# Hybrid attention layer with adaptive normalisation, gating and an output projection

A Trainium2 kernel in Tile, and a series of changes to it. Each change is traced through the code, then its result is given.

The kernel modulates and RMS-normalises a 512-token input held transposed in eight [128, 512] tiles `xT[k]`, projects it, runs attention branches and writes a gated output with the residual added. In the opening phase ACT squares each tile, DVE adds the squares, PE sums them over partitions into `pr`, and `rx` becomes the per-token inverse root. A SiLU row of the condition vector drives the modulation: `mod_pe` handles the first two channel blocks on PE, and `mod_rows` takes others on DVE with the broadcast copy `scrow`. `first_proj` then accumulates high and low halves of the modulated input and the weights in four `pj_q` banks and two `pj_kv` banks, while `fillers` are matmuls whose products are thrown away. Data dependencies between engines are tracked by the framework, and `in_order` adds edges that keep each engine's instructions of the opening phase in code order.

## The inputs

The reference program's inputs, by name, type and shape:

~~~text
x: float32 [1, 512, 1024]
c: float32 [1, 1024]
w_ada: float32 [1, 1024, 3072]
b_ada: float32 [1, 3072]
norm_gain: float32 [1, 1024]
w_in: float32 [1, 1024, 3096]
b_nsa_gate: float32 [1, 24]
q_gain_a: float32 [1, 64]
k_gain_a: float32 [1, 64]
sinks: float32 [1, 8]
q_gain_b: float32 [1, 64]
k_gain_cmp: float32 [1, 64]
k_gain_sel: float32 [1, 64]
k_gain_win: float32 [1, 64]
cmp_pos_k: float32 [1, 32, 64]
cmp_pos_v: float32 [1, 32, 64]
w_cmp_k1: float32 [1, 2048, 256]
w_cmp_k2: float32 [1, 256, 64]
w_cmp_v1: float32 [1, 2048, 256]
w_cmp_v2: float32 [1, 256, 64]
w_out: float32 [1, 1024, 1024]
rel_bias: float32 [32, 16]
~~~

## The kernel

This version passes the check below. Parts that the changes do not touch are left out, as marked.

~~~python
from contextlib import ExitStack, contextmanager
import numpy as np
import concourse.bass as bass
import concourse.tile as tile
from concourse import mybir
from concourse._compat import with_exitstack
F32 = mybir.dt.float32
F32R = mybir.dt.float32r
I32 = mybir.dt.int32
BF16 = mybir.dt.bfloat16
AF = mybir.ActivationFunctionType
OP = mybir.AluOpType
AX = mybir.AxisListType
PSUM = bass.MemoryType.PSUM
DRAM = bass.MemoryType.DRAM
S, D, HD, NB = 512, 1024, 64, 4
EPS = 1e-6
BIG = 1e30
MAGIC, NEWTON = 0x5F1FFFF9, (0.703952253, 2.38924456)
BUCKET_STARTS = [0, 1, 2, 3, 4, 5, 6, 7, 8, 9, 10, 11, 12, 13, 14, 15, 16, 19, 21, 24, 27, 31, 35, 40,
                 46, 52, 59, 67, 77, 87, 99, 113]
LINE = 640
GW = 280
AHEAD = 6
NT2 = 46
WAIT_L, WAIT_M = 4, (0, 4)
PER_A, PER_B = 3.6, (3.5, 1.6, 7)
NEAR = 256
ND = (9, (0, 0, 0, 0, 0, 1, 1, 0), 2)
NR = 4
LW = 4
PE_MODS = 2
TAIL = """
# ... lines 34 to 40 left out
def rev(ap):
    dims = [list(e) for e in ap.ap]
    step, n = dims[-1]
    dims[-1] = [-step, n]
    return bass.AP(tensor=ap.tensor, offset=ap.offset + step * (n - 1), ap=dims)
class Stream:
    def __init__(self, gen):
        self.gen, self.done, self.debt = gen, False, 0.0
    def adv(self, us):
        self.debt += us
        while not self.done and self.debt > 0:
            try:
                self.debt -= next(self.gen)
            except StopIteration:
                self.done = True
    def drain(self):
        self.adv(1e9)
@contextmanager
def in_order(tc, after=(), only=None):
    traced = tc.nc.cur_bb.bb.instructions
    n = len(traced)
    last = dict(after)
    yield last
    info = mybir.DependencyInfo(mybir.DependencyClass.NoSync, mybir.DependencyReason.DATA)
    for i in tc.nc.cur_bb.bb.instructions[n:]:
        if only and i.engine not in only:
            continue
        if i.engine in last:
            tc.add_manual_dep(i, last[i.engine].name, info, reason="in_order")
        last[i.engine] = i
@with_exitstack
def hybrid_layer_kernel(ctx, tc, A, out):
    nc = tc.nc
    PE, DVE, ACT, POOL, SP = nc.tensor, nc.vector, nc.scalar, nc.gpsimd, nc.sync
    dram = ctx.enter_context(tc.tile_pool(name="dram", bufs=1, space=DRAM))
    con = ctx.enter_context(tc.tile_pool(name="con", bufs=1))
    t2 = ctx.enter_context(tc.tile_pool(name="t2", bufs=NT2))
    rawp = ctx.enter_context(tc.tile_pool(name="rawp", bufs=5))
    pw = ctx.enter_context(tc.tile_pool(name="pw", bufs=4))
    pwo = ctx.enter_context(tc.tile_pool(name="pwo", bufs=8))
    ot = ctx.enter_context(tc.tile_pool(name="ot", bufs=4))
    sm = ctx.enter_context(tc.tile_pool(name="sm", bufs=2))
    def T2(dt, name):
        return t2.tile([128, S], dt, name=name, tag="t2")
    def rsqrt(v, n, name="n_y"):
        y = sm.tile([128, n], F32, name=name)
        t = sm.tile([128, n], F32, name="n_t")
        DVE.tensor_scalar(y.bitcast(I32), v.bitcast(I32), -0.5, float(MAGIC), op0=OP.mult, op1=OP.add)
        DVE.tensor_tensor(t, y, y, op=OP.mult)
        DVE.scalar_tensor_tensor(t, t, -0.375 * NEWTON[0], v, op0=OP.mult, op1=OP.mult)
        DVE.scalar_tensor_tensor(y, t, 0.375 * NEWTON[0] * NEWTON[1], y, op0=OP.add, op1=OP.mult)
        DVE.tensor_tensor(t, y, y, op=OP.mult)
        DVE.scalar_tensor_tensor(t, t, 64.0 / 9.0, v, op0=OP.mult, op1=OP.mult)
        DVE.scalar_tensor_tensor(t, t, -10.0 / 3.0, t, op0=OP.add, op1=OP.mult)
        DVE.scalar_tensor_tensor(y, t, 5.0, y, op0=OP.add, op1=OP.mult)
        return y
    cT = con.tile([128, 8], F32, name="cT")
    first = con.tile([128, 160], F32, name="first")
    prm, ident = first[:, 0:32], first[:, 32:160]
    rest = con.tile([128, 1223], F32, name="rest")
    sml, anti = rest[:, 0:416], rest[:, 416:544]
    pos = rest[:, 544:576].rearrange("p (a b) -> p a b", a=2)
# ... lines 103 to 107 left out
    ones = con.tile([128, 1], F32, name="ones")
    DVE.memset(ones, 1.0)
    ones_sq = con.tile([128, 128], F32, name="ones_sq")
    POOL.memset(ones_sq, 1.0)
    hh = [T2(F32R, f"hh{k}") for k in range(8)]
    hl = [T2(F32R, f"hl{k}") for k in range(8)]
    scrow = con.tile([128, D], F32, name="scrow")
    gate = con.tile([128, 8], F32, name="gate")
    line_d = dram.tile([2, 8, LINE], F32, name="line_d")
    kg = con.tile([128, HD], F32, name="kg")
    kgain = con.tile([128, 3], F32, name="kgain")
    nsink = con.tile([128, 8], F32, name="nsink")
    sc_col = con.tile([128, 8], F32, name="sc_col")
    prm1 = con.tile([128, 8], F32, name="prm1")
    prmg = con.tile([128, 16], F32, name="prmg")
    va = con.tile([128, NB, 128], F32, name="va")
    va_step = con.tile([128, NB - 1, 128], F32, name="va_step")
    vs = con.tile([128, NB, 128], F32, name="vs")
    vw = con.tile([128, NB, 128], F32, name="vw")
    gsig = con.tile([128, NB, 24], F32, name="gsig")
    grev = con.tile([128, NB, 24], F32, name="grev")
# ... lines 129 to 133 left out
    def load_next():
        if pending:
            g, h = pending.pop(0)
            t = rawp.tile([128, 4, GW], F32, name="raw")
            if g[:4] == "gate":
                raws[g, h] = t.rearrange("p a b -> p (a b)")[:, 0:D]
            elif g in OUT:
                raws[g, h] = t.rearrange("p a b -> p (a b)")[:, 0:D]
            else:
                raws[g, h] = t[:, :, 0:A["w_" + g].shape[3]]
            SP.dma_start(raws[g, h], A["w_" + g][h])
    COL = ("kv_cmp", "z_a0", "z_a1", "z_b0", "z_b1", "o0")
    OUT = ("o1", "o2", "o3")
# ... lines 147 to 150 left out
    def split(g, p):
        if g in COL:
            src = raws[g, p % 2][:, :, 128 * (p // 2):128 * (p // 2) + 128]
        else:
            src = raws[g, p // 2][:, 2 * (p % 2):2 * (p % 2) + 2, :]
        sh = [src.shape[1], src.shape[2]]
        view = lambda t: t[:, 0:sh[0] * sh[1]].rearrange("p (k n) -> p k n", k=sh[0])
        wh = view(pw.tile([128, 2 * GW], F32R, name="wh"))
        wl = view(pw.tile([128, 2 * GW], F32R, name="wl"))
        ACT.activation(wh, src, AF.Copy)
        DVE.tensor_tensor(wl, src, wh.bitcast(F32), op=OP.subtract)
        pieces[g, p] = (wh, wl)
        if p == 3 or (p == (2 if g in COL else 1)):
            load_next()
    def split_to(g, p, ahead):
        while split_done[0] < min(len(split_list), split_pos[g, p] + ahead + 1):
            n, q = split_list[split_done[0]]
            if not all((n, h) in raws for h in ((0, 1) if n in COL else (q // 2,))):
                break
            split(n, q)
            split_done[0] += 1
    st = ExitStack()
    stp = st.enter_context(tc.tile_pool(name="stp", bufs=1))
    ps_pj = ctx.enter_context(tc.tile_pool(name="ps_pj", bufs=2, space=PSUM))
    spb = st.enter_context(tc.tile_pool(name="spb", bufs=1, space=PSUM))
    xTp = stp.tile([128, 8, S], F32, name="xTp")
    xT = [xTp[:, k] for k in range(8)]
    ada, wst = {}, {}
    ada_ring = stp.tile([128, NR, 2 * D], F32, name="ada_ring")
    wst_ring = stp.tile([128, NR, 768], F32, name="wst_ring")
    def load_ada(k):
        t = ada_ring[:, k % NR]
        if k < PE_MODS:
            ada[k] = t.rearrange("p (a b c) -> p a b c", a=8, b=2)
            parts = t.rearrange("p (a b) -> p a b", a=4)
            n = k + 1
            for e in range(0, 4, n):
                SP.dma_start(parts[:, e:e + n], A["w_ada_cols"][k, e:e + n].rearrange("a p n -> p a n"))
        else:
            ada[k] = t.rearrange("p (a b) -> p a b", a=2)
            for e in range(2):
                SP.dma_start(ada[k][:, e], A["w_ada_rows"][k - PE_MODS][:, e])
    def load_wst(k):
        wst[k] = wst_ring[:, k % NR]
        SP.dma_start(wst[k], A["w_qkv_a"][k])
    scz = con.tile([128, 8, 32], F32, name="scz")
    macc = {}
    AB = con.tile([128, 8, 2], F32, name="AB")
    def mod_rows(k, es=(0, 1)):
        for e in es:
            factor, start = ((0.5, prm[:, k:k + 1]), (prmg[:, 8 + k:9 + k], prmg[:, k:k + 1]))[e]
            DVE.tensor_tensor_reduce(out=ada[k][:, e], in0=ada[k][:, e], in1=scrow, scale=factor, scalar=start,
                                     op0=OP.mult, op1=OP.add, accum_out=AB[:, k, 1 - e:2 - e])
    def mod_pe(k, between=lambda: None):
        pm = ps_pj.tile([128, 512], F32, name="pj")[:, 0:256]
        for j in range(8):
            c = j % 4
            if j == 4:
                between()
            PE.matmul(pm[32 * c:32 * c + 32, :], scz[:, j, :], ada[k][:, j].rearrange("p a b -> p (a b)"),
                      start=j < 4, stop=j >= 4, skip_group_check=True)
        macc[k] = stp.tile([128, 2, 128], F32, name="macc0", bufs=2)
        ACT.activation(macc[k].rearrange("p a b -> p (a b)"), pm, AF.Copy)
    pj_q = [spb.tile([128, 512], F32, name=f"sq{tb}") for tb in range(4)]
    pj_kv = [spb.tile([128, 2, 256], F32, name=f"skv{p}") for p in range(2)]
    line_raw = rawp.tile([128, 4, GW], F32, name="raw").rearrange("p a b -> p (a b)")
# ... lines 217 to 219 left out
    ws_ring = [[stp.tile([128, 768], F32R, name=f"sw{n}{e}") for e in "hl"] for n in range(3)]
    pcs = {}
    def mod_col(k):
        pc = pcs[k] = ps_pj.tile([128, 512], F32, name="pj")
        for s in range(2):
            PE.matmul(pc[:, s:s + 1], macc[k][:, s, :], ones, start=True, stop=True)
    def mod_ab(k):
        pc = pcs.pop(k)
        DVE.tensor_tensor(AB[:, k, 1:2], pc[:, 0:1], prm[:, k:k + 1], op=OP.add)
        DVE.scalar_tensor_tensor(AB[:, k, 0:1], pc[:, 1:2], prm1[:, k:k + 1], prm[:, 24 + k:25 + k],
                                 op0=OP.add, op1=OP.mult)
    def weights_high(k):
        ws[k] = ws_ring[k % 3]
        ACT.activation(ws[k][0], wst[k], AF.Copy)
    def weights_low(k):
        DVE.tensor_tensor(ws[k][1], wst[k], ws[k][0].bitcast(F32), op=OP.subtract)
    def scaled(k, by, parts=(slice(0, S),)):
        y[k] = xT[k]
        for c in parts:
            DVE.tensor_tensor(y[k][:, c], xT[k][:, c], by[:, c], op=OP.mult)
    def h_high(k, parts=(slice(0, S),)):
        hf[k] = T2(F32, "hf")
        for t in (hh[k], hf[k]):
            for c in parts:
                ACT.activation(t[:, c], y[k][:, c], AF.Identity, bias=AB[:, k, 1:2], scale=AB[:, k, 0:1])
    def h_low(k):
        DVE.tensor_tensor(hl[k], hf[k], hh[k].bitcast(F32), op=OP.subtract)
    def first_proj(k, n, tbs=range(NB)):
        h, w = ((hh[k], ws[k][0]), (hh[k], ws[k][1]), (hl[k], ws[k][0]))[n]
        f, l = k == 0 and n == 0, k == 7 and n == 2
        for tb in tbs:
            lt = h[:, tb * 128:(tb + 1) * 128]
            PE.matmul(pj_q[tb], lt, w[:, 0:512], start=f, stop=l, skip_group_check=True)
            PE.matmul(pj_kv[tb // 2][:, tb % 2, :], lt, w[:, 512:768], start=f and tb % 2 == 0, stop=l,
                      skip_group_check=True)
    with in_order(tc) as begun:
        zero = con.tile([128, 512], BF16, name="zero")
        DVE.memset(zero, 0.0)
        DVE.memset(ada_ring[:, 0, 0:1], 0.0)
        DVE.memset(wst_ring[:, 0, 0:1], 0.0)
        POOL.memset(lsb[0:8, 0:LINE - NEAR], BIG)
        ACT.dma_start(cT, A["cT"])
        ACT.dma_start(first, A["first"])
        for k in range(8):
            SP.dma_start(xT[k], A["xT"][k])
        for k in range(NR):
            load_ada(k)
            load_wst(k)
            if k == 0:
                SP.dma_start(bl, A["bias"])
        for a, b in ((0, 544), (544, 832), (832, 1223)):
            SP.dma_start(rest[:, a:b], A["rest"][:, a:b])
        DVE.memset(scz, 0.0)
        eps = con.tile([128, 1], F32, name="eps")
        root = con.tile([128, NB], F32, name="root")
        DVE.memset(eps, EPS)
        def fillers(n, over=None):
            for _ in range(n):
                l, m = (zero[:, 0:128], zero) if over is None else (over[:, 0:128], over[:, 128:256])
                PE.matmul(pj_kv[0].rearrange("p a b -> p (a b)")[:, 0:m.shape[1]], l, m, start=True, stop=True)
        fillers(ND[0])
        th = con.tile([128, 8], F32, name="th")
        ACT.activation(th, cT, AF.Tanh, scale=0.5)
        ACT.activation(root[:, 0:1], ones, AF.Sqrt)
        DVE.scalar_tensor_tensor(sc_col, th, 1.0, cT, op0=OP.add, op1=OP.mult)
        for e in range(2):
            diag = scrow[:, 512 * e:512 * e + 512].rearrange("p (j q) -> p j q", j=4)
            DVE.tensor_tensor(diag, ident[:, None, :].to_broadcast([128, 4, 128]),
                              sc_col[:, 4 * e:4 * e + 4][:, :, None].to_broadcast([128, 4, 128]), op=OP.mult)
            PE.matmul(pj_q[e], ones_sq, diag.rearrange("p j q -> p (j q)"), start=True, stop=True)
        DVE.tensor_scalar(scz[:, :, 0], sc_col, 0.5, None, op0=OP.mult)
        DVE.tensor_scalar(prm1, prm[:, 8:16], 1.0, None, op0=OP.add)
        DVE.tensor_tensor(prmg[:, 0:8], prm1, prm[:, 24:32], op=OP.mult)
        DVE.tensor_scalar(prmg[:, 8:16], prm[:, 24:32], 0.5, None, op0=OP.mult)
        halves = [slice(0, 256), slice(256, 512)]
        pr = ps_pj.tile([128, 512], F32, name="pj")
        pl = pj_q[3][0:40, 0:NEAR]
        def sums(acc, f, l, tbs=range(NB)):
            for tb in tbs:
                PE.matmul(pr[:, tb:tb + 1], acc[:, tb * 128:(tb + 1) * 128], ones, start=f and tb == 0,
                          stop=l and tb == NB - 1, skip_group_check=True)
        for k in range(8):
            sq = T2(F32, "sq")
            if k in (0, 3, 6):
                sacc = sq
            fillers(ND[1][k], xT[k])
            for n, c in enumerate(halves if k == 7 else [slice(0, S)]):
                ACT.activation(sq[:, c], xT[k][:, c], AF.Square)
                if k not in (0, 3, 6):
                    DVE.tensor_tensor(sacc[:, c], sacc[:, c], sq[:, c], op=OP.add)
                if k == 7:
                    sums(sacc, False, True, (2 * n, 2 * n + 1))
            if k in (2, 5):
                sums(sacc, k == 2, False)
        sx = con.tile([128, NB], F32, name="sx")
        ACT.activation(root, pr[:, 0:NB], AF.Sqrt, scale=1.0 / D, bias=eps)
        DVE.tensor_scalar(sx, pr[:, 0:NB], -0.5 / D, -0.5 * EPS, op0=OP.mult, op1=OP.add)
        rx, t = (con.tile([128, NB], F32, name=n) for n in ("rx", "rt"))
        DVE.reciprocal(rx, root)
        DVE.tensor_tensor(t, rx, rx, op=OP.mult)
        DVE.tensor_tensor(t, t, sx, op=OP.mult)
        DVE.scalar_tensor_tensor(rx, t, 1.5, rx, op0=OP.add, op1=OP.mult)
        for e in range(2):
            ACT.activation(scrow[:, 512 * e:512 * e + 512], pj_q[e], AF.Copy)
        mod_pe(0)
        rbp = ps_pj.tile([128, 512], F32, name="pj")
        for tb in range(NB):
            PE.transpose(rbp[:, tb * 128:(tb + 1) * 128], rx[:, tb:tb + 1].to_broadcast([128, 128]), ident)
        mod_col(0)
        PE.matmul(pl, bl[:, NEAR:NEAR + 40], bl[:, 0:NEAR], start=True, stop=True)
        fillers(ND[2])
        weights_high(0)
        scaled(0, rbp, halves[:1])
        mod_ab(0)
        scaled(0, rbp, halves[1:])
        hf[0] = T2(F32, "hf")
        for c in halves:
            ACT.activation(hh[0][:, c], y[0][:, c], AF.Identity, bias=AB[:, 0, 1:2], scale=AB[:, 0, 0:1])
        ACT.copy(lsb[0:40, LINE - NEAR:LINE], pl)
        ACT.activation(hf[0], y[0], AF.Identity, bias=AB[:, 0, 1:2], scale=AB[:, 0, 0:1])
        weights_low(0)
        scaled(1, rbp)
        h_low(0)
        scaled(2, rbp)
        def new_tile(k):
            if k == 4:
                ACT.activation(root[:, 0:1], ones, AF.Exp)
            h_high(k, halves if k < 4 else (slice(0, S),))
            if k < 7:
                mod_rows(k + 1)
            if k < 3:
                scaled(k + 2, rbp)
            h_low(k)
            if 4 <= k < 7:
                scaled(k + 1, rbp)
            if k < 7:
                weights_high(k + 1)
                weights_low(k + 1)
        for k in range(8):
            if k + NR < 8:
                load_ada(k + NR)
                load_wst(k + NR)
            elif k == LW:
                for _ in range(5):
                    load_next()
            first_proj(k, 0)
            if k == 0:
                first_proj(0, 1, (0, 1))
                mod_pe(1)
                weights_high(1)
                weights_low(1)
                first_proj(0, 1, (2, 3))
                mod_col(1)
# ... lines 373 to 377 left out
            if k == 0:
                ACT.copy(lsb[0:8, LINE - NEAR - 128:LINE - NEAR], lsb[0:8, LINE - NEAR:LINE - NEAR + 128])
                ACT.copy(lsb[32:40, 0:LINE - NEAR], lsb[32:40, LINE - NEAR:LINE - NEAR + 1].to_broadcast([8, LINE - NEAR]))
                for a in range(2):
                    SP.dma_start(line_d[a], lsb[32 * a:32 * a + 8, :])
# ... lines 383 to 385 left out
        DVE.scalar_tensor_tensor(kgain[:, 0:1], gains[:, 0:1], -(HD ** -0.5), gains[:, 2:3], op0=OP.mult, op1=OP.mult)
        DVE.scalar_tensor_tensor(kgain[:, 1:3], gains[:, 1:2].to_broadcast([128, 2]), -(HD ** -0.5), gains[:, 3:5],
                                 op0=OP.mult, op1=OP.mult)
        DVE.scalar_tensor_tensor(kg, qgb, HD ** -0.5, kgc, op0=OP.mult, op1=OP.mult)
        DVE.tensor_scalar(nsink, sinks, -1.0, None, op0=OP.mult)
    mp = ctx.enter_context(tc.tile_pool(name="mp", bufs=1))
    def W2(name, shape=(128, 512)):
        return mp.tile(list(shape), F32, name=name, tag="w2", bufs=5)
    qraw = mp.tile([128, NB, 512], F32, name="qraw")
    qsq = [T2(F32, f"qsq{tb}") for tb in range(NB)]
    kraw = T2(F32, "kraw").rearrange("p (t n) -> p t n", t=NB)
    ksq = W2("ksq").rearrange("p (t n) -> p t n", t=NB)
    for tb in range(NB):
        ACT.activation(qsq[tb], pj_q[tb], AF.Square)
    for p in range(2):
        ACT.activation(ksq[:, 2 * p:2 * p + 2], pj_kv[p][:, :, 0:128], AF.Square)
    for p in range(2):
        ACT.activation(kraw[:, 2 * p:2 * p + 2], pj_kv[p][:, :, 0:128], AF.Copy)
    for tb in range(NB):
        ACT.activation(qraw[:, tb], pj_q[tb], AF.Copy)
    for p in range(2):
        ACT.activation(va[:, 2 * p:2 * p + 2, :], pj_kv[p][:, :, 128:256], AF.Copy)
    st.close()
    ps_px = ctx.enter_context(tc.tile_pool(name="ps_px", bufs=1, space=PSUM))
    ps_t = ctx.enter_context(tc.tile_pool(name="ps_t", bufs=2, space=PSUM))
    ps_s = ctx.enter_context(tc.tile_pool(name="ps_s", bufs=2, space=PSUM))
    ps_o = ctx.enter_context(tc.tile_pool(name="ps_o", bufs=1, space=PSUM))
    def PT():
        return ps_t.tile([128, 512], F32, name="pt")
    n_pj = [0]
    def PJ():
        n_pj[0] += 1
        return (ps_px if n_pj[0] % 3 == 0 else ps_pj).tile([128, 512], F32, name="pj")
    def unit_nat(g, tbs, n, bank):
        cost = 3 * max(n, 256) * 0.000425
        for t, tb in enumerate(tbs):
            for k in range(8):
                split_to(g, k // 2, AHEAD)
                wh, wl = pieces[g, k // 2]
                for m, (h, w) in enumerate(((hh[k], wh), (hh[k], wl), (hl[k], wh))):
                    PE.matmul(bank[:, t * n:(t + 1) * n], h[:, tb * 128:(tb + 1) * 128], w[:, k % 2, :],
                              start=k == 0 and m == 0, stop=k == 7 and m == 2)
                yield cost
    def unit_col(g, ch, bank, src=(hh, hl), ahead=AHEAD):
        for k in range(8):
            split_to(g, 2 * ch + k // 4, ahead)
            wh, wl = (x[:, k % 4, :] for x in pieces[g, 2 * ch + k // 4])
            for m, (w, h) in enumerate(((wh, src[0][k]), (wh, src[1][k]), (wl, src[0][k]))):
                PE.matmul(bank, w, h, start=k == 0 and m == 0, stop=k == 7 and m == 2)
            yield 0.65
    chain = {}
    @contextmanager
    def block():
        with in_order(tc, chain, (PE.engine,)) as last:
            yield
        chain.update(last)
    HALF = (slice(0, 64), slice(64, 128))
# ... lines 443 to 445 left out
    for g in range(2):
        kT[0, g] = mp.tile([128, 2, S], F32R, name=f"kT0{g}")
        kTb[g] = mp.tile([128, 2, 2, S], F32R, name=f"kTb{g}")
        for br in range(2):
            kT[1 + br, g] = kTb[g][:, br]
    def sumsq(dst, src, nblk, on_act):
        sq = W2("sq")[:, 0:nblk * HD]
        if on_act:
            ACT.activation(sq.rearrange("p (a b) -> p a b", a=src.shape[1]) if len(src.shape) == 3 else sq,
                           src, AF.Square)
        else:
            POOL.tensor_tensor(sq, src, src, op=OP.mult)
        DVE.tensor_reduce(dst, sq.rearrange("p (b d) -> p b d", d=HD), AX.X, OP.add)
    def rnorm(ssq, n, name="n_y"):
        DVE.tensor_scalar(ssq, ssq, 1.0 / HD, EPS, op0=OP.mult, op1=OP.add)
        return rsqrt(ssq, n, name)
    def q_scale(src, rn, heads):
        qn = W2("qn", (128, 8, HD))
        DVE.tensor_tensor(qn.rearrange("p (t h) d -> p t h d", t=NB), src,
                          rn[:, :, :, None].to_broadcast([128, NB, 2, HD]), op=OP.mult)
        yield 0.0
        pt = PT()
        for tb in range(NB):
            PE.transpose(pt[:, tb * 128:(tb + 1) * 128], qn[:, 2 * tb:2 * tb + 2].rearrange("p a d -> p (a d)"), ident)
        blocks = lambda ap: ap.rearrange("p (t q) -> p t q", t=NB)
        for n, h in enumerate(heads):
            qs[h] = T2(F32R, f"qs{h}")
            high, low, part = blocks(qs[h][HALF[n], :]), blocks(qs[h][HALF[1 - n], :]), rev(blocks(pt[HALF[n], :]))
            ACT.activation(high, part, AF.Copy)
            DVE.tensor_tensor(low, part, high.bitcast(F32), op=OP.subtract)
        yield 0.44
# ... lines 477 to 493 left out
    def prep_a():
        ss = sm.tile([128, 40], F32, name="ss_a")
        for tb in range(NB):
            DVE.tensor_reduce(ss[:, 8 * tb:8 * tb + 8], qsq[tb].rearrange("p (b d) -> p b d", d=HD), AX.X, OP.add)
        DVE.tensor_reduce(ss[:, 32:40], ksq.rearrange("p t (g d) -> p (t g) d", d=HD), AX.X, OP.add)
        rn = rn_a[0] = rnorm(ss, 40, "n_a")
        yield 0.0
        yield from k_scale(0, kraw, rn[:, 32:40])
        yield from prep_q_a(0)
    def prep_q_a(r):
        pair = lambda ap: ap.rearrange("p (t g r) -> p t g r", t=NB, g=2)[:, :, :, r]
        q4 = qraw.rearrange("p t (g r d) -> p t g r d", g=2, r=4)
        yield from q_scale(q4[:, :, :, r], pair(rn_a[0][:, 0:32]), (r, 4 + r))
    X, vc, PTc = {}, {}, {}
    def cmp_x(kv, bank):
# ... lines 509 to 517 left out
        x = mp.tile([128, 2, 2, 32, 8], F32, name="pp", bufs=3)
# ... lines 519 to 524 left out
    def cmp_mlp():
        ph = ps_s.tile([128, 512], F32, name="s")
# ... lines 527 to 554 left out
        po = ps_s.tile([128, 512], F32, name="s")
        for hc in range(2):
            PE.matmul(po[0:64, 0:64], sT[:, hc, :], w2[:, 0, hc, :], start=hc == 0, stop=hc == 1)
        pv = ps_s.tile([128, 512], F32, name="s")
        for hc in range(2):
            PE.matmul(pv[:, 0:64], sTv[:, hc].rearrange("p a n -> p (a n)"), w2[:, 1, hc, :], start=hc == 0, stop=hc == 1)
        vd = mp.tile([128, 2, HD], F32, name="vd")
        DVE.tensor_tensor(vd, pv[:, None, 0:64].to_broadcast([128, 2, HD]),
                          own[:, :, None].to_broadcast([128, 2, HD]), op=OP.mult)
        for e in range(2):
            vc[e] = mp.tile([128, 2, HD], F32R, name=f"vc{e}")
        ACT.activation(vc[0], vd, AF.Copy)
        DVE.tensor_tensor(vc[1], vd, vc[0].bitcast(F32), op=OP.subtract)
        kcn = mp.tile([64, 2, HD], F32, name="kcn")
        sq = mp.tile([64, HD], F32, name="kcsq")
        ssk = sm.tile([128, 1], F32, name="ssk")
# ... lines 571 to 578 left out
        kTc = mp.tile([128, 2, 2, 32], F32R, name="kTc")
# ... lines 580 to 584 left out
    def cmp_attn():
        kTc = X["kTc"]
        L = [mp.tile([128, 2, 257], F32, name="pa", bufs=3).rearrange("p a b -> p (a b)")[:, 0:512]
             .rearrange("p (i h n) -> p i h n", i=2, n=32) for _ in range(2)]
        for i in range(NB):
            ps = ps_s.tile([128, 512], F32, name="s")
# ... lines 591 to 601 left out
        for e in range(2):
            Lv = L[e].rearrange("p i h n -> p (i h) n")
            m = sm.tile([128, 16], F32, name="cm")
# ... lines 605 to 608 left out
            dn = sm.tile([128, 16], F32, name="cd")
# ... lines 610 to 632 left out
    def gate_slice(q):
        for h in range(2):
            n, w = 2 * q + h, raws[f"gate{q}", h]
            DVE.tensor_tensor_reduce(out=w, in0=w, in1=scrow, scale=0.5, scalar=prm[:, 16 + n:17 + n],
                                     op0=OP.mult, op1=OP.add, accum_out=gate[:, n:n + 1])
            load_next()
            yield 0.0
    posts = []
    def with_posts(gen):
        for cost in gen:
            if posts:
                c = next(posts[0], None)
                if c is None:
                    posts.pop(0)
                else:
                    cost += c
            yield cost
    def flush_posts():
        while posts:
            yield from posts.pop(0)
    def post_k(ty, kr):
        ss = sm.tile([128, 8], F32, name="ss_k")
        sumsq(ss, kr.rearrange("p t n -> p (t n)"), 8, True)
        rn = rnorm(ss, 8)
        yield from k_scale(ty, kr, rn)
    def post_gate():
        gs = gsig.rearrange("p a b -> p (a b)")
        ACT.activation(gs, gs, AF.Tanh, scale=0.5)
        DVE.tensor_scalar(gs, gs, 0.5, 0.5, op0=OP.mult, op1=OP.add)
        pt = PT()
        PE.matmul(pt[:, 0:96], anti, gs, start=True, stop=True)
        DVE.tensor_copy(grev.rearrange("p a b -> p (a b)"), pt[:, 0:96])
        yield 0.2
    def post_q(qr, half):
        ss = sm.tile([128, 16], F32, name="ss_q")
        for p in range(2):
            sumsq(ss[:, 8 * p:8 * p + 8], qr[:, 2 * p:2 * p + 2].rearrange("p t n -> p (t n)"), 8, True)
        yield 0.0
        rn = rnorm(ss, 16).rearrange("p (t h) -> p t h", t=NB)
        for j in range(2):
            r = 2 * half + j
            yield from q_scale(qr[:, :, 128 * j:128 * j + 128].rearrange("p t (g d) -> p t g d", g=2),
                               rn[:, :, 2 * j:2 * j + 2], (8 + r, 12 + r))
    def cmp_side(kr):
        mlp = cmp_mlp()
        yield next(mlp)
        for _ in range(4):
            yield 0.0
        yield from post_k(1, kr)
        yield from mlp
    def gen1():
        for kv in range(2):
            b = PJ() if kv else ps_o.tile([128, 512], F32, name="po")
# ... lines 686 to 704 left out
        for half in range(2):
            qr = mp.tile([128, NB, 256], F32, name="pp", bufs=3)
# ... lines 707 to 730 left out
    TOK = (slice(0, 256), slice(256, 512))
    splits = {}
    def high(key, src, h, l):
        splits[key] = src, h, l
        ACT.activation(h, src, AF.Copy)
    def low(key):
        src, h, l = splits[key]
        DVE.tensor_tensor(l, src, h.bitcast(F32), op=OP.subtract)
    def y_full(c, o, z):
        yf[c] = T2(F32, "yf")
        DVE.scalar_tensor_tensor(yf[c], o, 0.5, z, op0=OP.mult, op1=OP.mult)
    def y_high(c):
        yh[c], yl[c] = T2(F32R, f"yh{c}"), T2(F32R, f"yl{c}")
        high(("y", c), yf[c], yh[c], yl[c])
        if c >= 4:
            r = c - 4
            for n, d, e in (("11", r, 0), ("12", c, 0), ("22", c, 1)):
                yp[n, r] = [x[d][:, TOK[e]] for x in (yh, yl)]
    def make_y(c, o, z):
        y_full(c, o, z)
        y_high(c)
        low(("y", c))
    def y_sums(r, second):
        (a0, a1), (b0, b1) = ([yf[c][:, t] for t in TOK] for c in (r, 4 + r))
        if not second:
            s12 = sums_y[r, 0] = T2(F32, "s12")
            DVE.tensor_tensor(s12[:, TOK[0]], a1, b1, op=OP.add)
            DVE.tensor_tensor(s12[:, TOK[1]], s12[:, TOK[0]], a0, op=OP.subtract)
        else:
            s34 = sums_y[r, 1] = T2(F32, "s34")
            DVE.tensor_tensor(s34[:, TOK[1]], b0, sums_y[r, 0][:, TOK[1]], op=OP.subtract)
            DVE.tensor_tensor(s34[:, TOK[0]], a0, a1, op=OP.subtract)
    def sums_high(r, second):
        t = [T2(F32R, n) for n in ("ysh", "ysl")]
        high(("s", r, second), sums_y[r, second], *t)
        for n, e in zip((("s1", "s2"), ("s3", "s4"))[second], TOK):
            yp[n, r] = [x[:, e] for x in t]
    sums_w = {}
    def w_block(g, p):
        if p[0] == "t":
            return sums_w[g, p]
        return raws[g, int(p[0]) - 1][:, 512 * int(p[1]) - 512:512 * int(p[1])]
    def w_sum(g, p):
        sums_w[g, p] = ot.tile([128, 512], F32, name="ot")
        a, b = {"t1": ("12", "11"), "t2": ("22", "t1"), "t3": ("22", "12"), "t4": ("21", "t2")}[p]
        DVE.tensor_tensor(sums_w[g, p], w_block(g, a), w_block(g, b), op=OP.subtract)
    def w_high(g, p):
        t = [pwo.tile([128, 512], F32R, name=n) for n in ("woh", "wol")]
        high((g, p), w_block(g, p), *t)
        pieces[g, p] = [x.rearrange("p (k n) -> p k n", k=4) for x in t]
    def gen2():
        posts.append(cmp_attn())
        for n in range(8):
            b = PJ()
            yield from with_posts(unit_col(f"z_{'ab'[n // 4]}{n % 4 // 2}", n % 2, b))
            posts.insert(0, post_z(n, b))
            if n in (1, 3):
                posts.append(gate_slice(2 + n // 2))
        yield from flush_posts()
    bias = {}
    def load_bias_a(r):
        t = mp.tile([128, 2, 256], F32, name="bias", bufs=4)
        src = line_d[0, r:r + 1, :]
        SP.dma_start(t, bass.AP(tensor=src.tensor, offset=src.offset + 256, ap=[[1, 128], [4 * LINE, 2], [1, 256]]))
        bias["a", r] = t
    def load_bias_b(r):
        for g in range(2):
            t = mp.tile([128, 512], F32, name="bias", bufs=4)
            src = line_d[1, 4 * g + r:4 * g + r + 1, :]
            SP.dma_start(t, bass.AP(tensor=src.tensor, offset=src.offset, ap=[[1, 128], [1, 512]]))
            bias["b", r, g] = t
    def slot_scores_both(sl, P):
        r = sl["id"][1]
        nm = sm.tile([128, 2, 2], F32, name="nm2", bufs=2)
        dn = sm.tile([128, 2, 2], F32, name="dn2", bufs=2)
        for g in range(2):
            ps = ps_s.tile([128, 512], F32, name="s")[:, 0:256].rearrange("p (b k) -> p b k", b=2)
# ... lines 808 to 817 left out
    def slot_scores(sl):
# ... lines 819 to 821 left out
        P = mp.tile([128, 2, 257], F32, name="pa", bufs=3) if kind == "a" else mp.tile([128, 2, 512], F32, name="pp", bufs=3)
# ... lines 823 to 825 left out
        nm = sm.tile([128, 2], F32, name="nm", bufs=4)
        dn = sm.tile([128, 2], F32, name="dn", bufs=4)
        if kind == "a":
            scores_a(r, i, lo, P, nm)
            P = P[:, :, 0:129]
        else:
            for g in range(2):
                ps = ps_s.tile([128, 512], F32, name="s")[:, 0:w]
# ... lines 834 to 838 left out
            P = P[:, :, 0:w]
# ... lines 840 to 842 left out
    def scores_a(r, i, lo, P, nm):
        ps = ps_s.tile([128, 512], F32, name="s").rearrange("p (g e k) -> p g e k", g=2, e=2)
# ... lines 845 to 857 left out
    def slot_scale(sl):
# ... lines 859 to 861 left out
        if br == 3:
            rr = sm.tile([128, 2, 2], F32, name="rr2", bufs=2)
# ... lines 864 to 869 left out
        rr = sm.tile([128, 2], F32, name="rr", bufs=4)
# ... lines 871 to 879 left out
    def slot_trans(sl):
# ... lines 881 to 883 left out
        if nb <= 2:
            T = T2(F32, "ptT").rearrange("p (g b q) -> p g b q", g=2, b=2)
# ... lines 886 to 895 left out
        else:
            sl["T"] = []
            for g in range(2):
                T = T2(F32, "ptT").rearrange("p (b q) -> p b q", b=4)
# ... lines 900 to 905 left out
    def slot_pv(sl):
        kind, r, br, i = sl["id"]
        if (kind, r) not in po:
            po[kind, r] = ps_o.tile([128, 512], F32, name="po")
# ... lines 910 to 981 left out
    def gen12():
        yield from gen1()
        yield from gen2()
# ... lines 985 to 995 left out
    for g in (1, 2, 3):
        for ch in range(2):
            n = 2 * g + ch
            fins[n] = mp.tile([128, S], F32, name="fin", tag="fx", bufs=6)
# ... lines 1000 to 1002 left out
    P_OUT = {"1": ("r", "11", "11", True, 0, 0), "2": ("v", "s1", "t1", True, 1, 1), "3": ("r", "s2", "t2", False, 1, 0),
# ... lines 1004 to 1009 left out
    def add_x(n, tok):
        POOL.dma_start(fins[n][:, tok], A["xT"][n][:, tok], accum_op=OP.add)
    def product(g, k):
        p, src, w, new, _, _ = P_OUT[k]
        if new:
            parts[g, p] = {"r": PJ, "v": lambda: ps_s.tile([128, 512], F32, name="s"), "w": PT}[p]()[:, 0:256]
        wh, wl = pieces["o" + g, w]
        for r in range(4):
            h, l = yp[src, r]
            for m, (a, b) in enumerate(((wh, h), (wh, l), (wl, h))):
                PE.matmul(parts[g, p], a[:, r, :], b, start=new and r == 0 and m == 0, stop=r == 3 and m == 2,
                          skip_group_check=True)
    def collect(g, k):
        p, _, _, _, ch, t = P_OUT[k]
        n = 2 * int(g) + ch
        f = fins[n][:, TOK[t]]
        if g != "3" and k in "123":
            ACT.activation(f, parts[g, p], AF.Copy, scale=gate[:, n:n + 1])
        else:
            DVE.scalar_tensor_tensor(f, parts[g, p], gate[:, n:n + 1], f, op0=OP.mult, op1=OP.add)
# ... lines 1030 to 1042 left out
    def plain(n):
        f = W2("fin")
        ACT.activation(f, bank[n], AF.Copy, scale=gate[:, n:n + 1])
        POOL.dma_start(f, A["xT"][n], accum_op=OP.add)
        SP.dma_start(out[n], f)
    def step(op, a, b):
# ... lines 1049 to 1083 left out
def _layout(inp):
    g = lambda n: np.asarray(inp[n])
    a = {}
    cc = np.ascontiguousarray
    a["xT"] = cc(g("x")[0].T.reshape(8, 128, S))
    halves = lambda t: cc(t.reshape(t.shape[0], 2, 4, t.shape[2]).transpose(1, 0, 2, 3))
    wa = g("w_ada")[0].reshape(8, 128, 3, 8, 128)[:, :, 0:2, 0:PE_MODS]
    a["w_ada_cols"] = cc(wa.reshape(4, 2, 128, 2, PE_MODS, 128).transpose(4, 0, 2, 1, 3, 5).reshape(PE_MODS, 4, 128, 512))
    wr = g("w_ada")[0].reshape(D, 3, 8, 128)
    a["w_ada_rows"] = cc(wr[:, 0:2, PE_MODS:].transpose(2, 3, 1, 0))
    for q in range(4):
        a[f"w_gate{q}"] = cc(wr[:, 2, 2 * q:2 * q + 2].transpose(1, 2, 0))
    w = g("w_in")[0].reshape(8, 128, -1)
    kp = lambda cols: halves(w[:, :, cols].transpose(1, 0, 2))
    ar = np.arange
    a["w_qkv_a"] = cc(w[:, :, 0:768])
    a["w_kv_cmp"] = kp(ar(1792, 2048))
    a["w_kv_sel"] = kp(ar(2048, 2304))
    a["w_kv_win_g"] = kp(np.concatenate([ar(2304, 2560), ar(3072, 3096)]))
    pair = lambda r: np.concatenate([ar(64 * r, 64 * r + 64), ar(256 + 64 * r, 256 + 64 * r + 64)])
    a["w_q_b0"], a["w_q_b1"] = (kp(1280 + np.concatenate([pair(2 * q), pair(2 * q + 1)])) for q in range(2))
    for n, base in (("a", 768), ("b", 2560)):
        for q in range(2):
            a[f"w_z_{n}{q}"] = kp(base + np.concatenate([pair(2 * q), pair(2 * q + 1)]))
    rows = np.concatenate([pair(r) for r in range(4)] + [512 + pair(r) for r in range(4)])
    wo = g("w_out")[0][rows].reshape(8, 128, 4, 256)
    for q in range(4):
        a[f"w_o{q}"] = halves(wo[:, :, q].transpose(1, 0, 2)) if q < 1 else cc(
            wo[:, :, q].reshape(2, 4, 128, 2, 128).transpose(0, 2, 3, 1, 4).reshape(2, 128, D))
    for n, name in enumerate(("w_cmp_k1", "w_cmp_v1")):
        a[f"w_cmp{n}"] = cc(g(name)[0].reshape(4, 4, 128, 256).transpose(0, 2, 1, 3))
    eye = np.eye(128, dtype=np.float32)
    a["cT"] = cc(g("c").reshape(8, 128).T)
    a["first"] = cc(np.concatenate([g("b_ada").reshape(24, 128).T, g("norm_gain").reshape(8, 128).T, eye], axis=1))
    smalls = np.concatenate([g(n)[0] for n in ("q_gain_a", "k_gain_a", "q_gain_b", "k_gain_sel", "k_gain_win",
                                               "k_gain_cmp", "b_nsa_gate", "sinks")])
    pair_col = lambda n: np.tile(g(n)[0], 2)[:, None]
    pos = np.stack([g("cmp_pos_k")[0].reshape(16, 128), g("cmp_pos_v")[0].reshape(16, 128)]).transpose(2, 0, 1)
    w2 = np.stack([g("w_cmp_k2")[0].reshape(2, 128, 64), g("w_cmp_v2")[0].reshape(2, 128, 64)]).transpose(2, 0, 1, 3)
    t = np.arange(S).reshape(NB, 128).T[::-1, :, None]
    own = (np.arange(128)[:, None] // 32 % 2 == np.arange(2)[None, :]).astype(np.float32)
    now = np.triu(np.ones((128, 128), np.float32))
    cmask = np.where(16 * np.arange(32)[None, None, :] + 31 <= t, 0.0, -BIG).astype(np.float32)
    a["rest"] = cc(np.concatenate([np.broadcast_to(smalls, (128, 416)), eye[::-1], pos.reshape(128, -1),
                                   w2.reshape(128, -1), cmask.reshape(128, -1), own,
                                   now, now[:, ::-1].T < 1]
                                  + [pair_col(n) for n in ("q_gain_a", "q_gain_b", "k_gain_a", "k_gain_sel", "k_gain_win")],
                                  axis=1).astype(np.float32))
    dist = NEAR // 2 - 1 - np.arange(NEAR)
    bucket = np.searchsorted(BUCKET_STARTS, np.maximum(dist, 0), side="right") - 1
    ok = dist >= 0
    bias = np.zeros((33, NEAR + 40), np.float32)
    bias[bucket[ok], np.nonzero(ok)[0]] = -1.0
    bias[32, np.nonzero(~ok)[0]] = BIG
    for n in range(2):
        bias[0:32, NEAR + 32 * n:NEAR + 32 * n + 8] = g("rel_bias")[:, 8 * n:8 * n + 8]
        bias[32, NEAR + 32 * n:NEAR + 32 * n + 8] = 1.0
    a["bias"] = bias
    return a
def kernel(**inputs):
    import concourse.bacc as bacc
    from concourse.bass_utils import run_bass_kernel_spmd
    nc = bacc.Bacc("TRN2", target_bir_lowering=False, num_devices=1)
    arrays, aps = {}, {}
    for name, arr in _layout(inputs).items():
        arrays[f"in_{name}"] = arr
        aps[name] = nc.dram_tensor(f"in_{name}", arr.shape, mybir.dt.from_np(arr.dtype), kind="ExternalInput").ap()
    out = nc.dram_tensor("out_dram", (8, 128, S), F32, kind="ExternalOutput").ap()
    with tile.TileContext(nc, auto_bufs=True) as tc:
        hybrid_layer_kernel(tc, aps, out)
    r = run_bass_kernel_spmd(nc, [arrays], core_ids=[0])
    return np.ascontiguousarray(r.results[0]["out_dram"].reshape(D, S).T).reshape(1, S, D)
~~~

## The check

Each version is built for the chip and then run in the instruction-level simulator with its race detector on. The run must end, and the outputs must be finite and agree with the reference within bounds. A version can fail by a data race (a PSUM bank conflict among them), a semaphore race, a deadlock, NaN or inf, wrong values, a read of memory that it has not written, or a refusal by the build. The simulator fills memory that was never written with NaN and refuses most reads of bytes that still belong to an earlier tile. Tile gives a tile its slot at its first write; tiles of one tag take their slots in the order in which the code first writes them, while other ready work may be reordered; a deadlock over slots is found when the kernel is built.

## Change 1, to the kernel above

~~~diff
--- before.py
+++ after.py
@@ -26,7 +26,7 @@
 WAIT_L, WAIT_M = 4, (0, 4)
 PER_A, PER_B = 3.6, (3.5, 1.6, 7)
 NEAR = 256
-ND = (9, (0, 0, 0, 0, 0, 1, 1, 0), 2)
+ND = (9, (0, 0, 1, 1, 1, 1, 2, 0), 2, 3)
 NR = 4
 LW = 4
 PE_MODS = 2
@@ -94,9 +94,8 @@
         DVE.scalar_tensor_tensor(t, t, -10.0 / 3.0, t, op0=OP.add, op1=OP.mult)
         DVE.scalar_tensor_tensor(y, t, 5.0, y, op0=OP.add, op1=OP.mult)
         return y
-    cT = con.tile([128, 8], F32, name="cT")
-    first = con.tile([128, 160], F32, name="first")
-    prm, ident = first[:, 0:32], first[:, 32:160]
+    first = con.tile([128, 168], F32, name="first")
+    cT, prm, ident = first[:, 0:8], first[:, 8:40], first[:, 40:168]
     rest = con.tile([128, 1223], F32, name="rest")
     sml, anti = rest[:, 0:416], rest[:, 416:544]
     pos = rest[:, 544:576].rearrange("p (a b) -> p a b", a=2)
@@ -258,7 +257,6 @@
         DVE.memset(ada_ring[:, 0, 0:1], 0.0)
         DVE.memset(wst_ring[:, 0, 0:1], 0.0)
         POOL.memset(lsb[0:8, 0:LINE - NEAR], BIG)
-        ACT.dma_start(cT, A["cT"])
         ACT.dma_start(first, A["first"])
         for k in range(8):
             SP.dma_start(xT[k], A["xT"][k])
@@ -294,40 +292,58 @@
         halves = [slice(0, 256), slice(256, 512)]
         pr = ps_pj.tile([128, 512], F32, name="pj")
         pl = pj_q[3][0:40, 0:NEAR]
-        def sums(acc, f, l, tbs=range(NB)):
-            for tb in tbs:
+        def sums(acc, f, l):
+            for tb in range(NB):
                 PE.matmul(pr[:, tb:tb + 1], acc[:, tb * 128:(tb + 1) * 128], ones, start=f and tb == 0,
                           stop=l and tb == NB - 1, skip_group_check=True)
+        def silu_row():
+            ex = con.tile([128, 8], F32, name="ex")
+            ACT.activation(ex, cT, AF.Exp, scale=-1.0)
+            DVE.tensor_scalar(ex, ex, 0.5, 0.5, op0=OP.mult, op1=OP.add)
+            DVE.reciprocal(ex, ex)
+            DVE.tensor_tensor(sc_col, ex, cT, op=OP.mult)
+            for j in range(8):
+                PE.transpose(pj_q[j // 4][:, 128 * (j % 4):128 * (j % 4) + 128],
+                             sc_col[:, j:j + 1].to_broadcast([128, 128]), ident)
+            DVE.tensor_scalar(scz[:, :, 0], sc_col, 0.5, None, op0=OP.mult)
+        def constants():
+            DVE.tensor_scalar(prm1, prm[:, 8:16], 1.0, None, op0=OP.add)
+            DVE.tensor_tensor(prmg[:, 0:8], prm1, prm[:, 24:32], op=OP.mult)
+            DVE.tensor_scalar(prmg[:, 8:16], prm[:, 24:32], 0.5, None, op0=OP.mult)
         for k in range(8):
-            sq = T2(F32, "sq")
-            if k in (0, 3, 6):
+            sq = stp.tile([128, S], F32, name="sacc") if k == 4 else T2(F32, "sq")
+            if k % 4 == 0:
                 sacc = sq
-            fillers(ND[1][k], xT[k])
             for n, c in enumerate(halves if k == 7 else [slice(0, S)]):
                 ACT.activation(sq[:, c], xT[k][:, c], AF.Square)
-                if k not in (0, 3, 6):
+                if k % 4:
                     DVE.tensor_tensor(sacc[:, c], sacc[:, c], sq[:, c], op=OP.add)
-                if k == 7:
-                    sums(sacc, False, True, (2 * n, 2 * n + 1))
-            if k in (2, 5):
-                sums(sacc, k == 2, False)
+            if k == 1:
+                silu_row()
+            if k == 4:
+                constants()
+            fillers(ND[1][k], xT[k])
+            if k == 3:
+                sums(sacc, True, False)
+        sums(sacc, False, True)
+        for e in range(2):
+            ACT.activation(scrow[:, 512 * e:512 * e + 512], pj_q[e], AF.Copy)
         sx = con.tile([128, NB], F32, name="sx")
-        ACT.activation(root, pr[:, 0:NB], AF.Sqrt, scale=1.0 / D, bias=eps)
+        ACT.activation(root, pr[:, 0:NB], AF.Ln, scale=1.0 / D, bias=eps)
         DVE.tensor_scalar(sx, pr[:, 0:NB], -0.5 / D, -0.5 * EPS, op0=OP.mult, op1=OP.add)
         rx, t = (con.tile([128, NB], F32, name=n) for n in ("rx", "rt"))
-        DVE.reciprocal(rx, root)
+        ACT.activation(rx, root, AF.Exp, scale=-0.5)
         DVE.tensor_tensor(t, rx, rx, op=OP.mult)
         DVE.tensor_tensor(t, t, sx, op=OP.mult)
         DVE.scalar_tensor_tensor(rx, t, 1.5, rx, op0=OP.add, op1=OP.mult)
-        for e in range(2):
-            ACT.activation(scrow[:, 512 * e:512 * e + 512], pj_q[e], AF.Copy)
         mod_pe(0)
+        fillers(ND[2])
         rbp = ps_pj.tile([128, 512], F32, name="pj")
         for tb in range(NB):
             PE.transpose(rbp[:, tb * 128:(tb + 1) * 128], rx[:, tb:tb + 1].to_broadcast([128, 128]), ident)
         mod_col(0)
         PE.matmul(pl, bl[:, NEAR:NEAR + 40], bl[:, 0:NEAR], start=True, stop=True)
-        fillers(ND[2])
+        fillers(ND[3])
         weights_high(0)
         scaled(0, rbp, halves[:1])
         mod_ab(0)
@@ -343,7 +359,7 @@
         scaled(2, rbp)
         def new_tile(k):
             if k == 4:
-                ACT.activation(root[:, 0:1], ones, AF.Exp)
+                ACT.preload_act_table_set("exp_and_others")
             h_high(k, halves if k < 4 else (slice(0, S),))
             if k < 7:
                 mod_rows(k + 1)
@@ -365,8 +381,8 @@
             first_proj(k, 0)
             if k == 0:
                 first_proj(0, 1, (0, 1))
+                weights_high(1)
                 mod_pe(1)
-                weights_high(1)
                 weights_low(1)
                 first_proj(0, 1, (2, 3))
                 mod_col(1)
@@ -1113,8 +1129,8 @@
     for n, name in enumerate(("w_cmp_k1", "w_cmp_v1")):
         a[f"w_cmp{n}"] = cc(g(name)[0].reshape(4, 4, 128, 256).transpose(0, 2, 1, 3))
     eye = np.eye(128, dtype=np.float32)
-    a["cT"] = cc(g("c").reshape(8, 128).T)
-    a["first"] = cc(np.concatenate([g("b_ada").reshape(24, 128).T, g("norm_gain").reshape(8, 128).T, eye], axis=1))
+    a["first"] = cc(np.concatenate([g("c").reshape(8, 128).T, g("b_ada").reshape(24, 128).T,
+                                    g("norm_gain").reshape(8, 128).T, eye], axis=1))
     smalls = np.concatenate([g(n)[0] for n in ("q_gain_a", "k_gain_a", "q_gain_b", "k_gain_sel", "k_gain_win",
                                                "k_gain_cmp", "b_nsa_gate", "sinks")])
     pair_col = lambda n: np.tile(g(n)[0], 2)[:, None]
~~~

The change loads `cT` inside `first`, adds `silu_row` and `constants` to the squares loop, regroups the sums, computes `rx` through `Ln` and `Exp`, and reorders fillers and weight splits. Two things are to be checked: whether `pj_q[0]` and `pj_q[1]` hold the doubled SiLU row when `scrow` copies them, and whether `pr` accumulates all eight squared tiles across both `sums` calls before `root` reads it.

`silu_row` runs at `k == 1`. It forms exp(-c), then 0.5·`ex` + 0.5, then the reciprocal 2/(1 + exp(-c)), so `sc_col` is twice SiLU. `cT` is `first[:, 0:8]`, and `_layout` puts `g("c")` in those eight columns, ahead of 32 for `prm` and 128 for `ident`. Eight transposes of a broadcast column fill `pj_q[j // 4]` at offset `128 * (j % 4)`, four blocks of 128 per 512-column bank. The `scrow` copies follow the loop and precede `first_proj`, so they read that doubled row.

`sacc` restarts at k = 0 and k = 4 and takes in three further squares each time. Only `tb == 0` of the first `sums` call has `start`. The Trainium skill's "PSUM — Partial Sum Buffer" says this clears the bank's written bits, and later matmuls overwrite clear columns and add to set ones. Columns 1 to 3 therefore overwrite once, and `sums(sacc, False, True)` adds to all four. The PE work between the calls, the fillers at k = 4 to 6, targets `pj_kv[0]`, which is another bank. `root` and `sx` come after the second call, so they read all eight squares.

Verdict: it passes the check.

Result: the version passed the check.

## Change 2, on top of change 1

~~~diff
--- before.py
+++ after.py
@@ -265,30 +265,18 @@
             load_wst(k)
             if k == 0:
                 SP.dma_start(bl, A["bias"])
-        for a, b in ((0, 544), (544, 832), (832, 1223)):
+        for a, b in ((0, 416), (416, 832), (832, 1090), (1090, 1223)):
             SP.dma_start(rest[:, a:b], A["rest"][:, a:b])
         DVE.memset(scz, 0.0)
         eps = con.tile([128, 1], F32, name="eps")
         root = con.tile([128, NB], F32, name="root")
         DVE.memset(eps, EPS)
-        def fillers(n, over=None):
+        def fillers(n, behind=None):
+            l, m = (zero[:, 0:128], zero) if behind is None else (behind[:, 0:128], behind[:, 128:384])
             for _ in range(n):
-                l, m = (zero[:, 0:128], zero) if over is None else (over[:, 0:128], over[:, 128:256])
                 PE.matmul(pj_kv[0].rearrange("p a b -> p (a b)")[:, 0:m.shape[1]], l, m, start=True, stop=True)
         fillers(ND[0])
-        th = con.tile([128, 8], F32, name="th")
-        ACT.activation(th, cT, AF.Tanh, scale=0.5)
-        ACT.activation(root[:, 0:1], ones, AF.Sqrt)
-        DVE.scalar_tensor_tensor(sc_col, th, 1.0, cT, op0=OP.add, op1=OP.mult)
-        for e in range(2):
-            diag = scrow[:, 512 * e:512 * e + 512].rearrange("p (j q) -> p j q", j=4)
-            DVE.tensor_tensor(diag, ident[:, None, :].to_broadcast([128, 4, 128]),
-                              sc_col[:, 4 * e:4 * e + 4][:, :, None].to_broadcast([128, 4, 128]), op=OP.mult)
-            PE.matmul(pj_q[e], ones_sq, diag.rearrange("p j q -> p (j q)"), start=True, stop=True)
-        DVE.tensor_scalar(scz[:, :, 0], sc_col, 0.5, None, op0=OP.mult)
-        DVE.tensor_scalar(prm1, prm[:, 8:16], 1.0, None, op0=OP.add)
-        DVE.tensor_tensor(prmg[:, 0:8], prm1, prm[:, 24:32], op=OP.mult)
-        DVE.tensor_scalar(prmg[:, 8:16], prm[:, 24:32], 0.5, None, op0=OP.mult)
+        ACT.preload_act_table_set("natural_log_exp_and_others")
         halves = [slice(0, 256), slice(256, 512)]
         pr = ps_pj.tile([128, 512], F32, name="pj")
         pl = pj_q[3][0:40, 0:NEAR]
~~~

The change deletes the tanh-based block that filled `sc_col`, `scz`, `prm1`, `prmg` and `pj_q`, preloads an activation table set, widens the `xT`-fed fillers and recuts the `rest` loads. Two things are to be checked: whether `silu_row` and `constants` write everything the deleted block wrote before its first reader, and whether `first_proj` discards what `fillers` leave in `pj_kv[0]` before it is read.

The deleted block wrote `th`, `root[:, 0:1]`, `sc_col`, `scrow`, `pj_q[0]`, `pj_q[1]`, `scz[:, :, 0]`, `prm1` and `prmg`. `th` was read only inside it. `silu_row` at `k == 1` writes `sc_col`, both banks and `scz[:, :, 0]`. `constants` at `k == 4` writes `prm1` and `prmg`. The copies after the loop fill all 1,024 columns of `scrow`, and the `Ln` activation fills all four columns of `root` before `rx` reads them. `mod_pe(0)`, `mod_ab(0)` and `mod_rows` stand after the loop, so each reader finds its data.

A filler fed by `xT[k]` now puts 256 finite columns in `pj_kv[0]`. In `first_proj(0, 0)` the `tb` = 0 matmul has `start` true, which clears the written bits of the whole 512-column bank and overwrites columns 0 to 255. The `tb` = 1 matmul finds clear bits and overwrites 256 to 511. The Trainium skill's "TensorE: Matmul & The Clock Gate" has matmuls complete in program order, so filler products are gone before `ksq` reads the bank. The four `rest` slices join at 416, 832 and 1090 and still cover 0 to 1223.

Verdict: it passes the check.

Result: the version passed the check.

## Change 3, on top of change 2

~~~diff
--- before.py
+++ after.py
@@ -26,7 +26,7 @@
 WAIT_L, WAIT_M = 4, (0, 4)
 PER_A, PER_B = 3.6, (3.5, 1.6, 7)
 NEAR = 256
-ND = (9, (0, 0, 1, 1, 1, 1, 2, 0), 2, 3)
+ND = (9, (0, 0, 0, 2, 3, 3, 2, 0), 2, 3)
 NR = 4
 LW = 4
 PE_MODS = 2
@@ -347,7 +347,7 @@
         scaled(2, rbp)
         def new_tile(k):
             if k == 4:
-                ACT.preload_act_table_set("exp_and_others")
+                ACT.activation(root[:, 0:1], ones, AF.Exp)
             h_high(k, halves if k < 4 else (slice(0, S),))
             if k < 7:
                 mod_rows(k + 1)
~~~

The change alters how many filler matmuls follow each square in the `xT` loop, and replaces the preload of `exp_and_others` with an `Exp` activation that writes `root[:, 0:1]`. Two things are to be checked: whether `root` has no remaining reader when `new_tile(4)` overwrites its first column, and whether every filler product in `pj_kv[0]` is replaced by `first_proj` before the bank is read.

`root` is a [128, 4] tile. `ACT.activation(root, pr[:, 0:NB], AF.Ln, scale=1.0 / D, bias=eps)` writes all of it, and `ACT.activation(rx, root, AF.Exp, scale=-0.5)` reads it back. The Newton steps that follow use `rx`, `t` and `sx`. `new_tile` is defined below these lines, so the `Exp` of `ones` that it issues at `k == 4` is traced later on the same ACT queue, which is strict FIFO, with the write-after-read on `root` tracked as well. Only column 0 of a spent scratch tile is changed, and `rx` keeps its value.

The new counts give 2, 3, 3 and 2 fillers at k = 3 to 6, ten in place of six. Each multiplies `behind[:, 0:128]` by `behind[:, 128:384]`, both loaded fp32 values, into the first 256 columns of `pj_kv[0]`. All ten stand before `first_proj(0, 0)` in PE order. There the `tb` = 0 matmul starts the bank, clearing its written bits and overwriting columns 0 to 255, and `tb` = 1 overwrites 256 to 511. The `ksq`, `kraw` and `va` reads come after the projection and see only its sums.

Verdict: it passes the check.

Result: the version passed the check.

## Change 4, on top of change 2

~~~diff
--- before.py
+++ after.py
@@ -272,11 +272,11 @@
         root = con.tile([128, NB], F32, name="root")
         DVE.memset(eps, EPS)
         def fillers(n, behind=None):
-            l, m = (zero[:, 0:128], zero) if behind is None else (behind[:, 0:128], behind[:, 128:384])
+            l = zero[:, 0:128] if behind is None else behind.bitcast(BF16)[:, 0:128]
             for _ in range(n):
-                PE.matmul(pj_kv[0].rearrange("p a b -> p (a b)")[:, 0:m.shape[1]], l, m, start=True, stop=True)
+                PE.matmul(pj_kv[0].rearrange("p a b -> p (a b)"), l, zero, start=True, stop=True)
         fillers(ND[0])
-        ACT.preload_act_table_set("natural_log_exp_and_others")
+        ACT.activation(root[:, 0:1], ones, AF.Ln)
         halves = [slice(0, 256), slice(256, 512)]
         pr = ps_pj.tile([128, 512], F32, name="pj")
         pl = pj_q[3][0:40, 0:NEAR]
@@ -347,7 +347,7 @@
         scaled(2, rbp)
         def new_tile(k):
             if k == 4:
-                ACT.preload_act_table_set("exp_and_others")
+                ACT.activation(root[:, 0:1], ones, AF.Exp)
             h_high(k, halves if k < 4 else (slice(0, S),))
             if k < 7:
                 mod_rows(k + 1)
~~~

The change makes `fillers` multiply a BF16 view of `xT[k]` by `zero` over all of `pj_kv[0]`, and replaces both table preloads with activations that write `root[:, 0:1]`. Two things are to be checked: whether whatever those products leave in `pj_kv[0]` is discarded by `first_proj` before any read, and whether `root` holds only the `Ln` of `pr` when `rx` reads it.

`behind` is `xT[k]`, 512 fp32 values per partition. `behind.bitcast(BF16)[:, 0:128]` covers the first 64 of them as 64 high halves and 64 low halves, 8,192 low halves over 128 partitions. A low half is 16 mantissa bits read as a sign, eight exponent bits and seven fraction bits. Of 65,536 patterns 254 are NaN, so full-precision data give about 32 NaNs per tile. `ND[1]` makes `k == 2` the first tile for which a filler is issued on `xT[k]`, and `l` enters the array as its weights there. Multiplying by `zero` does not remove a NaN. A chip would not be harmed: the Trainium skill's "PSUM — Partial Sum Buffer" has a starting matmul clear the bank's bits, and `first_proj(0, 0)` overwrites all of `pj_kv[0]`. The check, however, forbids NaN.

For `root`, the early `Ln` of `ones` puts 0 in column 0. The later `Ln` of `pr` rewrites all four columns before `rx` reads them, and the `Exp` in `new_tile(4)` comes after that read. This place holds; NaN weights reach the PE array in the fillers of the squares loop.

Verdict: it produces NaN or inf.

Result: the version produced NaN or inf.

~~~text
NonfiniteError: the PE array's copy of I-212's weights has 26 nan elements, 0.15869140625%
~~~
